# A change to a kernel

A Trainium2 kernel in Tile. Each change is traced through the code before it is run; then its result is given, and at the end why.

## The inputs

From the reference program:

~~~python
D_MODEL = 2048
BATCH = 1
SEQ = 256
DEPTH = 1
HEAD_DIM = 64
N_Q_HEADS = 16
N_KV_HEADS = 2
GQA_GROUP = N_Q_HEADS // N_KV_HEADS
ATTN_WIDTH = N_Q_HEADS * HEAD_DIM
KV_WIDTH = N_KV_HEADS * HEAD_DIM
WINDOW = 128
BLOCK = 128
MIX_WIDTH = D_MODEL
CONV_WIDTH = MIX_WIDTH - ATTN_WIDTH
CONV_GROUP_SIZE = 64
N_CONV_GROUPS = CONV_WIDTH // CONV_GROUP_SIZE
CONV_KERNEL = 31
IN_WIDTH = ATTN_WIDTH + 2 * KV_WIDTH + 2 * CONV_WIDTH
D_FF = 5632
LN_EPS = 1e-5
DEEPNORM_ALPHA = (2.0 * DEPTH) ** 0.25
DEEPNORM_BETA = (8.0 * DEPTH) ** -0.25
ATTN_SCALE = 1.0 / math.sqrt(HEAD_DIM)
kernel_name = "hymba_swa_sink_conformer_conv_macaron_deepnorm"
_drawn_inputs = setup_inputs
def setup_inputs(seed: int = 0) -> dict:
    key = jax.random.key(seed)
    ks = jax.random.split(key, 24)
    L = DEPTH
    nrm = lambda k, shape, s: jax.random.normal(k, shape, jnp.float32) * s
    gain = lambda k, n: 1.0 + nrm(k, (L, n), 0.02)
    return {
        "x": nrm(ks[0], (BATCH, SEQ, D_MODEL), 1.0),
        "ffn1_w_gate": nrm(ks[1], (L, D_MODEL, D_FF), D_MODEL ** -0.5),
        "ffn1_w_up": nrm(ks[2], (L, D_MODEL, D_FF), D_MODEL ** -0.5),
        "ffn1_w_down": nrm(ks[3], (L, D_FF, D_MODEL), D_FF ** -0.5 * DEEPNORM_BETA),
        "ln1_g": gain(ks[4], D_MODEL),
        "ln1_b": nrm(ks[5], (L, D_MODEL), 0.02),
        "w_in": nrm(ks[6], (L, D_MODEL, IN_WIDTH), D_MODEL ** -0.5),
        "b_in": nrm(ks[7], (L, IN_WIDTH), 0.02),
        "attn_sinks": nrm(ks[8], (L, N_Q_HEADS), 0.5),
        "conv_dw_w": nrm(ks[9], (L, CONV_KERNEL, CONV_WIDTH), CONV_KERNEL ** -0.5),
        "conv_dw_b": nrm(ks[10], (L, CONV_WIDTH), 0.02),
        "conv_ln_g": gain(ks[11], CONV_WIDTH),
        "conv_ln_b": nrm(ks[12], (L, CONV_WIDTH), 0.02),
        "w_out": nrm(ks[13], (L, MIX_WIDTH, D_MODEL), MIX_WIDTH ** -0.5 * DEEPNORM_BETA),
        "b_out": nrm(ks[14], (L, D_MODEL), 0.02),
        "ln2_g": gain(ks[15], D_MODEL),
        "ln2_b": nrm(ks[16], (L, D_MODEL), 0.02),
        "ffn2_w_gate": nrm(ks[17], (L, D_MODEL, D_FF), D_MODEL ** -0.5),
        "ffn2_w_up": nrm(ks[18], (L, D_MODEL, D_FF), D_MODEL ** -0.5),
        "ffn2_w_down": nrm(ks[19], (L, D_FF, D_MODEL), D_FF ** -0.5 * DEEPNORM_BETA),
        "ln3_g": gain(ks[20], D_MODEL),
        "ln3_b": nrm(ks[21], (L, D_MODEL), 0.02),
    }
def setup_inputs(seed=0):
    import zlib
    import numpy as np
    out = dict(_drawn_inputs(seed))
    spreads = {}
    factors = {'ln1_g': 2.81,
     'b_in': 6.866,
     'attn_sinks': 48.72,
     'conv_dw_b': 6.252,
     'conv_ln_g': 102.507,
     'conv_ln_b': 102.192,
     'b_out': 29.601,
     'ln2_g': 2.712,
     'ln2_b': 2.874,
     'ln3_g': 23.669,
     'ln3_b': 22.844,
     'ln1_b': 5.714}
    for name, (base, spread) in spreads.items():
        noise = np.random.default_rng([zlib.crc32(name.encode()), seed]).standard_normal(out[name].shape)
        drawn = base * np.exp(spread * noise) if base else spread * noise
        out[name] = __import__('jax').numpy.asarray(drawn.astype(out[name].dtype))
    for name, factor in factors.items():
        out[name] = (out[name] * factor).astype(out[name].dtype)
    return out
~~~

## The kernel

This version passes the check below. Parts that the changes do not touch are left out, as marked.

~~~python
import math
from contextlib import ExitStack
import concourse.bass as bass
import concourse.tile as tile
from concourse import mybir
from concourse._compat import with_exitstack
from concourse.masks import make_identity
F32 = mybir.dt.float32
F32R = mybir.dt.float32r
BF16 = mybir.dt.bfloat16
I32 = mybir.dt.int32
AF = mybir.ActivationFunctionType
ALU = mybir.AluOpType
AX = mybir.AxisListType
PSUM = bass.MemoryType.PSUM
P = 128
D = 2048
S = 256
DFF = 5632
KT = D // P
JT = DFF // P
PARTS = ((0, 16), (16, 32), (32, 44))
KINDS = ("SCCSCCCC", "SCCSCCCC", None)
BLOCKS = {"S": 7, "C": 4}
UP = (
    ((2, "C"), (3, "C"), (0, "S"), (4, "C"), (1, "S"), (5, "C"), (6, "C"), (7, "C")),
    ((0, "S"), (2, "C"), (3, "C"), (1, "S"), (4, "C"), (5, "C"), (6, "C"), (7, "C")),
)
SUMMED = (0, 1)
JG = 2
NC_ = D // 512
HD = 64
NT = 8
CK = 31
ALPHA = 2.0 ** 0.25
SCALE = 1.0 / math.sqrt(HD)
EPS = 1e-5
NEG = -1e30
RSQRT_SEED = float(0x5F3759DF)
RAW_BUFS = 4
RING = 8
LEAD = 7
SKEW = 6
BEHIND = 7
AHEAD = 1.2
PACE = 0.64
LAST = 8
BC = 6
ORDER = "ccqqccqqccqqcc"
CAP = 1.6
FILL = 4.0
CONV_AT = (1, 3, 1)
HB = 5
TURNS = 4
WARM = 15
POOL_FIRST = (2, 3)
POOL_SPLITS = range(8, 76)
ZB = 5
LN_AT = (
    {0: "z0 z1 z2 z3", 5: "t0 t1 | s0 s1", 6: "l t2 t3 | s2", 7: "l | s3", 8: "l", 9: "l"},
    {0: "z0 z1", 1: "l", 2: "l z2 z3", 3: "w", 6: "t0 t1 | s0", 7: "l t2 t3 | s1", 8: "l | s2", 9: "l | s3", 10: "l"},
)
ATT = ((1, 1, 3, 3, 6, 8, 9), (1, 2, 4, 4, 6, 8, 9))
ENGINES = {getattr(mybir.EngineType, e) for e in ("PE", "DVE", "Activation", "Pool", "SP")}
class Steps:
    def __init__(self, nc, pool, sources, head, pooled, xT, x_raw, xcat):
        self.nc, self.pool, self.sources, self.head, self.pooled = nc, pool, sources, head, pooled
        self.xT, self.x_raw, self.xcat = xT, x_raw, xcat
        self.loaded = self.open = self.whole = self.done = self.used = self.now = 0
        self.jobs, self.ready, self.pending, self.sets = [], {}, [], 0
        self.later, self.background, self.backlog = [], None, 0.0
        self.paced, self.soon = False, []
        self.most = len(sources)
        n = KT // 2
        self.order = [g * n + t for t in range(TURNS) for g in range(2)]
        self.order += [g * n + t for g in range(2) for t in range(TURNS, n)]
    def get_x(self, k0, nk):
        k = slice(k0, k0 + nk)
        src = self.xT[k0 // 2].rearrange("p (k n) -> p k n", k=2)
        self.nc.sync.dma_start(self.x_raw[:, k], src)
        self.jobs.append((None, self.x_raw[:, k], self.xcat[:, k]))
    def get(self, raw, n, at, width):
        src = self.sources[n][:, at : at + width] if n >= 4 else self.head[n, at // 512]
        self.nc.sync.dma_start(raw[:, at : at + width], src)
        self.jobs.append((n, raw[:, at : at + width], at))
    def raw(self):
        n = self.loaded
        self.loaded += 1
        self.open += 1
        return self.pool.tile([P, 1024], F32, tag="raw", name=f"raw{n}", bufs=RAW_BUFS)
# ... lines 91 to 111 left out
    def load_set(self, n):
        raws = [self.raw(), self.extra.tile([P, 1024], F32, tag="rawx", name=f"rawx{n}", bufs=2)]
        self.sets += 1
        self.loaded += 3
        for raw, src in zip(raws, self.sources[n][0]):
            self.nc.sync.dma_start(raw, src)
        for i, work in enumerate((self.zeroth, self.first, self.second, self.third)):
            self.jobs.append((n + i, raws, work))
    def upper(self, n, raw):
        pair = [self.pool.tile([P, 1024], F32R, tag=t, name=f"{t}{n}", bufs=RING) for t in ("hi", "lo")]
        raw = raw if isinstance(raw, list) else [raw]
# ... lines 123 to 126 left out
        def lower():
            for x_, hi, lo in parts:
                self.nc.vector.tensor_tensor(out=lo, in0=x_, in1=hi.bitcast(F32), op=ALU.subtract)
            self.vector(1.14 if len(raw) * w == 1024 else 0.6)
            self.ready[n] = pair
            while self.whole in self.ready:
                self.whole += 1
        return lower
    def flush(self, most=9):
        while most > 0 and self.pending:
            self.pending.pop(0)()
            most -= 1
    def sub(self, out, a, b):
        self.nc.vector.tensor_tensor(out=out, in0=a, in1=b, op=ALU.subtract)
        self.vector(0.6)
    def zeroth(self, n, raws):
        zero = self.upper(n, raws[0])
        self.flush()
        raws.append(zero)
    def first(self, n, raws):
        a, b = ([r[:, :512], r[:, 512:]] for r in raws[:2])
        t = [self.act.tile([P, 512], F32, tag="bc", name=f"sum{n}", bufs=BC) for _ in range(2)]
        raws.append(t)
        self.sub(t[0], b[0], a[0])
        self.sub(t[1], b[1], t[0])
        self.pending = [raws[2], self.upper(n, t)]
    def second(self, n, raws):
        b = [raws[1][:, :512], raws[1][:, 512:]]
        self.sub(b[0], b[1], b[0])
        self.pending.append(self.upper(n, raws[1]))
        self.flush(1)
    def third(self, n, raws):
        a1 = raws[0][:, 512:]
        self.sub(a1, a1, raws[3][1])
        three = self.upper(n, a1)
        self.flush(1)
        def ended():
            three()
            self.open -= 1
            self.sets -= 1
            self.load()
        self.pending.append(ended)
    def split(self):
        nc = self.nc
        if not self.jobs:
            return self.flush()
        n, raw, at = self.jobs.pop(0)
        if callable(at):
            at(n, raw)
            self.load()
        elif n is None:
            nc.scalar.copy(at[:, :, 0, :], raw)
            nc.vector.tensor_tensor(out=at[:, :, 1, :], in0=raw, in1=at[:, :, 0, :].bitcast(F32), op=ALU.subtract)
        elif self.paced and raw.shape[1] == 1024:
            lower = self.upper(n, raw)
            self.flush()
            self.jobs.pop(0)
            def ended():
                lower()
                self.open -= 1
                self.load()
            self.pending.append(ended)
        else:
            if n not in self.ready:
                self.ready[n] = [
                    self.pool.tile([P, 1024], F32R, tag=t, name=f"{t}{n}", bufs=RING) for t in ("hi", "lo")
                ]
            cols = slice(at, at + raw.shape[1])
            hi, lo = (t[:, cols] for t in self.ready[n])
            nc.scalar.copy(hi, raw)
            self.flush()
            eng = nc.gpsimd if n in self.pooled else nc.vector
            eng.tensor_tensor(out=lo, in0=raw, in1=hi.bitcast(F32), op=ALU.subtract)
            if eng is nc.vector:
                self.vector(1.16, 1.3)
            if cols.stop == 1024:
                self.whole = n + 1
        while self.jobs and self.jobs[0][0] == "free":
            self.jobs.pop(0)
            self.open -= 1
            self.load()
    def ahead(self, most):
        while most > 0 and self.jobs:
            n = self.jobs[0][0]
            if n is not None and n >= min(self.used + LEAD, self.done + RING, self.most):
                self.flush(most)
                break
            self.split()
            most -= 1
    def can(self):
        n = self.jobs[0][0] if self.jobs else None
        return bool(self.jobs) and (n is None or n < min(self.used + LEAD, self.done + RING, self.most))
    def pace(self, us, ending=False):
        self.tensor(us)
        while self.backlog < AHEAD and not ending:
            more = self.can() or self.pending
            if self.soon and (not more or self.whole - self.used >= 3):
                self.soon.pop(0)()
            elif self.can():
                self.split()
            elif self.pending:
                self.flush(1)
            else:
                break
    def drain(self):
        while self.soon:
            self.soon.pop(0)()
    def take(self):
        n = self.used
        self.used += 1
        while n >= self.whole:
            if self.pending:
                self.flush(1)
            else:
                self.split()
        return self.ready.pop(n)
    def release(self):
        self.done += 1
    def until(self, n=None):
        self.most = len(self.sources) if n is None else self.used + n
    def at(self, delay, work, after=False):
        self.later.append((self.now + delay, after, work))
    def vector(self, us, ready=0.0):
        self.backlog = max(self.backlog, ready) + us
    def tensor(self, us):
        self.backlog = max(0.0, self.backlog - us)
    def tick(self, us):
        self.tensor(us)
        if self.background is not None:
            self.background()
    def step(self, us=2.6):
        self.now += 1
        self.tensor(us)
        for after in (False, True):
            due = [x for x in self.later if x[0] <= self.now and x[1] == after]
            self.later = [x for x in self.later if not (x[0] <= self.now and x[1] == after)]
            for x in due:
                x[2]()
            if not after and not self.paced:
                self.drain()
                self.ahead(2)
        if self.background is not None:
            self.background()
@with_exitstack
# ... lines 271 to 273 left out
):
    nc = tc.nc
    const = ctx.enter_context(tc.tile_pool(name="const", bufs=1))
    small = ctx.enter_context(tc.tile_pool(name="small", bufs=4))
    wpool = ctx.enter_context(tc.tile_pool(name="wpool", bufs=1))
    act = ctx.enter_context(tc.tile_pool(name="act", bufs=1))
    dram = ctx.enter_context(tc.tile_pool(name="dram", bufs=2, space=bass.MemoryType.DRAM))
    psA = ctx.enter_context(tc.tile_pool(name="psA", bufs=2, space=PSUM))
    psB, psC = (ctx.enter_context(tc.tile_pool(name=n, bufs=2, space=PSUM)) for n in ("psB", "psC"))
    xcat = act.tile([P, KT, 2, S], F32R, tag="xcat", name="xcat0")
    sources = []
    def add_set(kind, both):
        sources.extend(both if kind == "C" else [(both, n) for n in range(4)])
    def down_order(n):
        half = n // 2
        order = [(c, t) for c in range(NC_) for t in range(half)]
        if n <= NT:
            return order
        return sorted(order, key=lambda x_: (x_[0] // 2, x_[0] < 2 and x_[1] >= half - 2, x_[0], x_[1]))
    def add_ffn(wu, wd):
        for (j0, j1), kinds in zip(PARTS, KINDS):
# ... lines 295 to 318 left out
    xt = act.tile([P, 2, D], F32, tag="xt", name="xt")
    st = Steps(nc, wpool, sources, head, pooled, xT, xt.rearrange("p b (k n) -> p (b k) n", n=S), xcat)
    st.load()
    ones = act.tile([P, 1024], BF16, tag="z", name="ones", bufs=ZB)
    nc.vector.memset(ones[:, :256], 1.0)
    idle = psA.tile([P, 2, 512], F32, tag="gu", name="idle")
    for _ in range(WARM):
        nc.tensor.matmul(idle[:, 0, :256], ones[:, :P], ones[:, :256], start=True, stop=True)
    ident = const.tile([P, P], F32, name="ident")
    make_identity(nc, ident)
    mask = const.tile([P, 3 * P], BF16, name="mask")
# ... lines 330 to 335 left out
    bias = const.tile([P, 26], F32, name="bias")
    cw_sb = const.tile([P, NT, CK], F32, name="cw_sb")
    cp_sb = const.tile([P, 3, NT], F32, name="cp_sb")
    psink = const.tile([P, NT, 2, 2], F32, name="psink")
    nsink = const.tile([P, NT, 2, 2], F32, name="nsink")
    def load_constants():
        nc.sync.dma_start(bias, b_in)
        nc.sync.dma_start(cw_sb, cw)
        nc.sync.dma_start(cp_sb, cpar)
        nc.sync.dma_start(
            psink, sinks.rearrange("t b h -> (t b h)").partition_broadcast(P).rearrange("p (t b h) -> p t b h", t=NT, b=2)
        )
        nc.gpsimd.tensor_scalar(out=nsink, in0=psink, scalar1=-1.0, scalar2=None, op0=ALU.mult)
        nc.gpsimd.tensor_scalar(out=bias[:, 18:], in0=bias[:, 18:], scalar1=0.5, scalar2=None, op0=ALU.mult)
        nc.gpsimd.tensor_scalar(out=cw_sb, in0=cw_sb, scalar1=0.5, scalar2=None, op0=ALU.mult)
    def load_tokens(b):
        nc.sync.dma_start(xt[:, b], x[b * P : (b + 1) * P, :])
        st.at(4, lambda: nc.scalar.mul(xt[:, b], xt[:, b], ALPHA))
    def row_chunk(r, c, name):
        t = act.tile([P, 512], F32, tag="bc", name=name, bufs=BC)
        nc.sync.dma_start(t, rows[r, c * 512 : (c + 1) * 512].partition_broadcast(P))
        return t
    waiting = []
    def settle():
        if waiting:
            waiting.pop(0)()
    def evacuate(ps, b, c, factor, stats, stay=False, at=0):
        width = ps.shape[1]
        x_ = xt[:, b, c * 512 + at : c * 512 + at + width]
        y = ps if stay else x_
        nc.vector.scalar_tensor_tensor(out=y, in0=ps, scalar=factor, in1=x_, op0=ALU.mult, op1=ALU.add)
        st.vector(0.66, 0.3)
        if stats is not None:
            settle()
            w = 512 * NC_ // stats[b].shape[1]
            for g in range(0, width, w):
                nc.vector.bn_stats(out=stats[b][:, (512 * c + at + g) // w, :], in_=y[:, g : g + w])
    def new_stats(name, parts=1):
        tiles = [small.tile([P, NC_ * (1 + b), 6], F32, tag=f"st{b}", name=f"{name}{b}", bufs=1) for b in range(2)]
        return [t[:, : NC_ * (parts if b else 1)] for b, t in enumerate(tiles)]
    def rsqrt(var, y, between=()):
        v = small.tile([P, 1], F32, tag="rs_v", name="rs_v")
        w = small.tile([P, 1], F32, tag="rs_w", name="rs_w")
        t = small.tile([P, 1], F32, tag="rs_t", name="rs_t")
# ... lines 380 to 390 left out
    def norm_to_features(b, stats, par, gcol, xc):
# ... lines 392 to 394 left out
        def turn(c):
            if c % 2 == 0:
                tps.append(psA.tile([P, 2, 4, P], F32, tag="gu", name=f"tp{b}_{c}"))
            tp = tps[c // 2][:, c % 2]
            for k in range(4):
                nc.tensor.transpose(tp[:, k], zs[c][:, k * P : (k + 1) * P], ident)
        def scale(c):
            tp = tps[c // 2][:, c % 2]
            k4, cols = slice(4 * c, 4 * c + 4), slice(b * P, (b + 1) * P)
            full = zs[c].rearrange("p (k n) -> p k n", k=4)
            for k in range(4):
                g, be = (lnp[:, gcol + n, 4 * c + k : 4 * c + k + 1] for n in range(2))
                nc.scalar.activation(full[:, k], tp[:, k], AF.Identity, scale=g, bias=be)
            nc.scalar.copy(xc[:, k4, 0, cols], full)
            waiting.append(lambda: nc.vector.tensor_tensor(
                out=xc[:, k4, 1, cols], in0=full, in1=xc[:, k4, 0, cols].bitcast(F32), op=ALU.subtract
            ))
        def centre(c):
            zs[c] = act.tile([P, 512], F32, tag="z", name=f"z{b}_{c}", bufs=ZB)
            nc.vector.scalar_tensor_tensor(
                out=zs[c], in0=xt[:, b, c * 512 : (c + 1) * 512], scalar=mv[:, 0:1],
                in1=rp.to_broadcast([P, 512]), op0=ALU.subtract, op1=ALU.mult,
            )
        parts = {"z": centre, "t": turn, "s": scale, "l": lambda c: settle(), "w": lambda c: st.until()}
        if b == 0:
            st.until(behind)
        nc.vector.bn_aggr(out=mv, in_=stats[b].rearrange("p c s -> p (c s)"))
        rsqrt(mv[:, 1:2], r, waiting)
        rp = (psB, psC)[b].tile([P, 512], F32, tag="acc", name=f"rp{b}")[:, 0:1]
        nc.vector.tensor_copy(rp, r)
        for at, plan in LN_AT[b].items():
            at += behind - SKEW if b == 1 and at >= SKEW else 0
            for late, names in enumerate(plan.split("|")):
                for name in names.split():
                    work = lambda part=parts[name[0]], c=int(name[1:] or 0): part(c)
                    work() if at == 0 else st.at(at, work, late == 1)
    def residuals(par, row, more, eng, start, every):
        def scale():
            for b in range(2):
                nc.vector.tensor_scalar(
                    out=par[:, b, 3:4], in0=par[:, b, 2:3], scalar1=ALPHA, scalar2=None, op0=ALU.mult
                )
                nc.vector.tensor_scalar(
                    out=par[:, b, 1:2], in0=par[:, b, 0:1], scalar1=par[:, b, 3:4], scalar2=-1.0,
                    op0=ALU.mult, op1=ALU.mult,
                )
        st.at(start, scale)
        for c in range(NC_):
            at = start + 1 + c * every
            def get(c=c, at=at):
                g, be = row_chunk(row, c, f"rg{row}_{c}"), row_chunk(row + 1, c, f"rb{row}_{c}")
                bo = row_chunk(more, c, f"ro{row}_{c}") if more is not None else None
                ys = [xt[:, b, c * 512 : (c + 1) * 512] for b in range(2)]
                def on(out, a, b_, op):
                    def work():
                        eng.tensor_tensor(out=out, in0=a, in1=b_, op=op)
                        if eng is nc.vector:
                            st.vector(0.6)
                    return (lambda: st.soon.append(work)) if st.paced else work
                work = [lambda: nc.scalar.mul(be, be, ALPHA)]
                if more is not None:
                    work.append(on(be, be, bo, ALU.add))
                for b in range(2):
                    work.append(lambda b=b: nc.scalar.activation(
                        ys[b], ys[b], AF.Identity, scale=par[:, b, 3:4], bias=par[:, b, 1:2]
                    ))
# ... lines 461 to 464 left out
    def norm_to_rows(b, stats, par, gb, store, kept):
# ... lines 466 to 469 left out
        def parts(c):
            at = 0
            for y in ins[c]:
                yield y, slice(at, at + y.shape[1])
                at += y.shape[1]
        def scaled(c):
            for y, cols in parts(c):
                nc.vector.scalar_tensor_tensor(
                    out=y, in0=y, scalar=mv[:, 0:1], in1=gb[c][0][:, cols], op0=ALU.subtract, op1=ALU.mult
                )
        def last(c):
            for y, cols in parts(c):
                nc.vector.scalar_tensor_tensor(
                    out=ys[c][:, cols], in0=y, scalar=r, in1=gb[c][1][:, cols], op0=ALU.mult, op1=ALU.add
                )
            store(b, c, ys[c], nc.sync)
        if b == 0:
            scaled(0)
            rsqrt(mv[:, 1:2], r, [lambda c=c: scaled(c) for c in range(1, NC_)])
        else:
            s = small.tile([P, 1], F32, tag="rs_v", name="rs_s")
            w = small.tile([P, 1], F32, tag="rs_w", name="rs_w")
            t = small.tile([P, 1], F32, tag="rs_t", name="rs_t")
            y = small.tile([P, 1], F32, tag="rs_y", name="rs_y")
# ... lines 494 to 511 left out
    def mm3(ps, s_hi, s_lo, m_hi, m_lo, start, stop):
        nc.tensor.matmul(ps, s_hi, m_hi, start=start, stop=False)
        nc.tensor.matmul(ps, s_hi, m_lo, start=False, stop=False)
        nc.tensor.matmul(ps, s_lo, m_hi, start=False, stop=stop)
    def block(x_, k, b):
        return x_[:, k, b * P : (b + 1) * P] if x_.shape[2] == S else x_[:, 2 * k + b]
    def token_mm(ps, lhs, k0, t, nk, b, w):
        for q in range(2):
            k = 2 * t + q
            x_ = [block(y, k0 + k, b) for y in lhs]
            n = slice(q * 512, (q + 1) * 512)
            mm3(ps, *x_, w[0][:, n], w[1][:, n], k == 0, k == nk - 1)
    def token_mm_part(ps, lhs, t, nk, b, w, low):
        for q in range(2):
            k = 2 * t + q
            at = (slice(None), k, slice(b * P, (b + 1) * P))
            n = slice(q * 512, (q + 1) * 512)
            if low:
                nc.tensor.matmul(ps, lhs[1][at], w[0][:, n], start=False, stop=k == nk - 1)
            else:
                nc.tensor.matmul(ps, lhs[0][at], w[0][:, n], start=k == 0, stop=False)
                nc.tensor.matmul(ps, lhs[0][at], w[1][:, n], start=False, stop=False)
    def token_group(xc, skew):
        lhs = (xc[:, :, 0, :], xc[:, :, 1, :])
        ps = [(psB, psC)[b].tile([P, 512], F32, tag="acc", name=f"grp{b}") for b in range(2)]
        held = []
# ... lines 538 to 558 left out
    def first_groups(xc, done, begun):
        lhs = (xc[:, :, 0, :], xc[:, :, 1, :])
        both = [[p.tile([P, 512], F32, tag="acc", name=f"grp{b}") for b, p in enumerate((psB, psC))]]
        gu = psA.tile([P, 2, 512], F32, tag="gu", name="grp")
# ... lines 563 to 596 left out
    def begin(ps, lhs, w):
        for i, (x_, y) in enumerate(((0, 0), (1, 0), (0, 1))):
            for b in range(2):
                nc.tensor.matmul(
                    ps[b], lhs[x_][:, 0, b * P : (b + 1) * P], w[y][:, :512], start=i == 0, stop=False
                )
    def tokens_by_pairs(lhs, k0, nk, factor):
        half = nk // 2
        for c in range(NC_):
            sums = [psB.tile([P, 512], F32, tag="acc", name=f"acc{b}") for b in range(2)]
# ... lines 607 to 620 left out
    def tokens_by(lhs, k0, nk, factor, stats, finish, kept=None, lag=0):
# ... lines 622 to 624 left out
        held, sums, halves = [], {}, []
        for n, (c, t) in enumerate(order):
            if t == 0:
                sums[c] = [psB.tile([P, 512], F32, tag="acc", name="acc0")]
                if kept is not None and c in (1, 2):
                    gu = psA.tile([P, 2, 512], F32, tag="gu", name="acc1")
                    sums[c].append(gu[:, 0])
                    halves.append(gu[:, 1, :256])
                else:
                    sums[c].append(psC.tile([P, 512], F32, tag="acc", name="acc1"))
                if kept is not None and c > 0:
                    kept[1, c] = [sums[c][1]] if c < NC_ - 1 else halves
            w = st.take()
# ... lines 638 to 642 left out
            while len(held) > behind:
                c1, t1, w1 = held.pop(0)
                token_mm(sums[c1][1], lhs, k0, t1, nk, 1, w1)
                st.release()
            if t == half - 1 and not held:
                evacuate(sums[c][1], 1, c, factor, stats, kept is not None and c > 0)
            if n == len(order) - 1 and skew:
                finish(0)
            st.step()
        for n, (c, t, w) in enumerate(held):
            if kept is not None and n == skew - 2:
                for h, ps in enumerate(halves):
                    for _, t, w in held[n:]:
# ... lines 656 to 664 left out
                break
            ends = kept is not None and n == skew - 3
            token_mm(sums[c][1], lhs, k0, t, 2 * t + 2 if ends else nk, 1, w)
            if ends:
                evacuate(sums[c][1], 1, c, factor, None)
            st.release()
            if t == half - 1:
                evacuate(sums[c][1], 1, c, factor, stats, kept is not None and c > 0)
            if n == skew - 1:
                finish(1)
            st.step()
    def by_sums(kinds, blocks, out, shared):
        one, seven = (p.tile([P, 512], F32, tag="acc", name="sum") for p in (psB, psC))
        mid = psA.tile([P, 2, 512], F32, tag="gu", name="sum")
        two, four = (p.tile([P, 512], F32, tag="acc", name="sum") for p in (psB, psC))
        end = psA.tile([P, 2, 512], F32, tag="gu", name="sum")
        bank = {1: one, 7: seven, 5: mid[:, 0], 6: mid[:, 1], 2: two, 4: four, 3: end[:, 0], 0: end[:, 1]}
        final = kinds.rindex("S")
        uses = {k: kinds.count("S") for k in (1, 5, 6, 7)}
        uses |= {k: kinds.count("S") + 2 * kinds.count("C") for k in (2, 3, 4)} | {0: 2 * kinds.count("C")}
        left, ending = dict(uses), [False]
        def product(k, x_, w, half):
            cols = slice(half * 512, (half + 1) * 512)
            left[k] -= 1
            mm3(bank[k], *x_, w[0][:, cols], w[1][:, cols], left[k] == uses[k] - 1, left[k] == 0)
            st.pace(PACE, ending[0])
        for n, kind in enumerate(kinds):
            if kind == "S":
                at = lambda name, n=n: blocks(n, name)
                u = [st.take() for _ in range(2)]
                product(1, at("11"), u[0], 0)
                product(5, at("S1"), u[1], 0)
                product(6, at("S2"), u[1], 1)
                u.append(st.take())
                product(7, at("S3"), u[2], 0)
                st.step(0)
                product(2, at("12"), u[0], 1)
                st.release()
                st.release()
                u.append(st.take())
                product(4, at("22"), u[3], 0)
                product(3, at("S4"), u[2], 1)
                st.release()
                st.release()
                if n == final:
                    st.drain()
                    shared(bank)
                st.step(0)
                continue
            for i, (p, q) in enumerate(((2, 4), (3, 0))):
                w = st.take()
                for k, row, at in ((p, "1", (0, i)), (q, "2", (1, i))):
                    ending[0] = n == len(kinds) - 1 and k in (3, 0)
                    for half in range(2):
                        product(k, blocks(n, row + "12"[half]), w, half)
                    if n == len(kinds) - 1 and i == 0:
                        out(at, bank[k])
                if n == len(kinds) - 1 and i == 1:
                    for k, at in ((p, (0, i)), (q, (1, i))):
                        out(at, bank[k])
                st.release()
                st.step(0)
    def down_by_sums(hh, hl, kinds, factor):
# ... lines 728 to 732 left out
        def blocks(t, name):
            n = firsts[t] + places[kinds[t]].index(name)
            return hh[:, n], hl[:, n]
        for c in range(0, NC_, 2):
            ys = {(i, j): xt[:, 1 - i, (c + j) * 512 : (c + j + 1) * 512] for i in range(2) for j in range(2)}
            def add(out, ps, other):
                nc.vector.scalar_tensor_tensor(out=out, in0=ps, scalar=factor, in1=other, op0=ALU.mult, op1=ALU.add)
                st.vector(0.62, 0.3)
            def plus(y, t):
                nc.vector.tensor_tensor(out=y, in0=y, in1=t, op=ALU.add)
                st.vector(0.6)
            def shared(bank, ys=ys):
                tmp = [act.tile([P, 512], F32, tag="z", name="part", bufs=ZB) for k in range(4)]
                nc.scalar.mul(tmp[0], bank[1], factor)
                add(tmp[1], bank[6], tmp[0])
                add(tmp[3], bank[5], tmp[1])
                add(ys[1, 1], bank[5], ys[1, 1])
                add(tmp[2], bank[7], tmp[1])
                for n, (at, k) in enumerate((((0, 0), 0), ((0, 1), 3), ((1, 0), 2), ((1, 1), 2))):
                    st.soon.append(lambda y=ys[at], t=tmp[k]: plus(y, t))
            by_sums(kinds, blocks, lambda at, ps, ys=ys: add(ys[at], ps, ys[at]), shared)
    def ffn(xc, tag, skew, begun, prepare, finish, kept=None):
        with tc.tile_pool(name=f"ffn{tag}", bufs=2) as pool:
            st.extra, st.act = pool, act
            lhs = (xc[:, :, 0, :], xc[:, :, 1, :])
            xs = pool.tile([P, len(SUMMED), 2, 4, P], F32R, tag="xs", name="xs", bufs=1)
            def sums_of(n):
                k = 2 * SUMMED[n]
                full = act.tile([P, 2, 2, P], F32, tag="z", name="full", bufs=ZB)
                part = act.tile([P, 4, P], F32, tag="z", name="sums", bufs=ZB)
                both = [x_[:, k : k + 2].bitcast(F32) for x_ in lhs]
                nc.vector.tensor_tensor(
                    out=full.rearrange("p k b n -> p k (b n)"), in0=both[0], in1=both[1], op=ALU.add
                )
                block_sums(part, [full[:, 0, 0], full[:, 0, 1], full[:, 1, 0], full[:, 1, 1]])
                nc.scalar.copy(xs[:, n, 0], part)
                nc.vector.tensor_tensor(out=xs[:, n, 1], in0=part, in1=xs[:, n, 0].bitcast(F32), op=ALU.subtract)
            def block_sums(out, x_):
                for o, y, z, op in (
                    (out[:, 0], x_[0], x_[2], ALU.add), (out[:, 2], x_[1], x_[0], ALU.subtract),
                    (out[:, 1], out[:, 0], x_[1], ALU.subtract), (out[:, 3], x_[3], out[:, 1], ALU.subtract),
                ):
                    nc.vector.tensor_tensor(out=o, in0=y, in1=z, op=op)
                    st.vector(0.2)
            def up_blocks(t, name):
                if name[0] == "S":
                    return [xs[:, SUMMED.index(t), i, int(name[1]) - 1] for i in range(2)]
                k, b = 2 * t + int(name[1]) - 1, 2 - int(name[0])
                return [x_[:, k, b * P : (b + 1) * P] for x_ in lhs]
            for part, ((j0, j1), kinds) in enumerate(zip(PARTS, KINDS)):
# ... lines 783 to 785 left out
                hh, hl = (pool.tile([P, count, P], F32R, tag=t, name=f"{t}{part}", bufs=1) for t in ("hh", "hl"))
                gated = []
                def gate(g, b, ps, sl):
                    if not gated:
                        gated.append(pool.tile([P, 4, 4, 2, 32], F32, tag="ht", name="ht"))
                    f = slice(2 * (g % 2), 2 * (g % 2) + 2)
                    sides = [x_.rearrange("p (f j n) -> p f j n", f=2, j=4) for x_ in (sl, ps[:, JG * P :])]
                    nc.vector.tensor_tensor(out=gated[0][:, f, :, b], in0=sides[0], in1=sides[1], op=ALU.mult)
                    st.vector(0.33)
                def group(g, ps):
                    for b in range(2):
                        sl = act.tile([P, JG * P], F32, tag="z", name="sl", bufs=ZB)
                        nc.scalar.activation(sl, ps[b][:, : JG * P], AF.Silu)
                        gate(g, b, ps[b], sl)
                    if g % 2:
                        turn(g // 2, gated.pop())
                def turn(g, ht, hh=hh, hl=hl, kinds=kinds):
                    hr = pool.tile([P, 4, 2 * P], F32, tag="ht", name="hr")
                    nc.vector.transpose(hr.rearrange("p f n -> p (f n)"), ht.rearrange("p f j b n -> p (f j b n)"))
                    st.vector(1.25)
                    far = dram.tile([4, 32, 4, 2 * P], F32, tag="far", name="far")
                    for t in range(4):
                        nc.gpsimd.dma_start(far[:, :, t].rearrange("f r n -> r f n"), hr[32 * t : 32 * t + 32])
                    hf = pool.tile([P, 8 * P], F32, tag="ht", name="hf")
                    nc.gpsimd.dma_start(hf, far.rearrange("f r t n -> (f r) (t n)"))
                    def parted(at, src):
                        hi, lo = (x_[:, at : at + src.shape[1]] for x_ in (hh, hl))
                        if len(src.shape) == 4:
                            hi, lo = (x_.rearrange("p k (t i) -> p k t i", t=4) for x_ in (hi, lo))
                        nc.scalar.copy(hi, src)
                        nc.vector.tensor_tensor(out=lo, in0=src, in1=hi.bitcast(F32), op=ALU.subtract)
                        st.vector(src.shape[1] * 0.13 + 0.08)
                    def split(hf, t):
                        full = hf.rearrange("p (t k i) -> p k t i", t=4, k=8)
                        if kinds is None:
                            return parted(8 * g + 4 * t, full[:, 4 * t : 4 * t + 4])
                        kind = kinds[2 * g + t]
                        at = sum(BLOCKS[k] for k in kinds[: 2 * g + t])
                        some = full[:, 4 * t : 4 * t + 4]
                        if kind == "C":
                            return parted(at, some)
                        sums = act.tile([P, 4, P], F32, tag="z", name="sums", bufs=ZB)
                        view = sums.rearrange("p k (t i) -> p k t i", t=4)
                        block_sums(view, [some[:, k] for k in range(4)])
                        parted(at, some[:, 1:])
                        parted(at + 3, sums)
                    st.at(6, lambda: st.soon.extend([lambda t=t: split(hf, t) for t in range(2)]))
                def pair(g, ups):
                    tmp, places = [], {(0, 0): 0, (0, 1): 2, (1, 0): 1, (1, 1): 3}
                    def add(out, ps, other):
                        nc.vector.tensor_tensor(out=out, in0=ps, in1=other, op=ALU.add)
                        st.vector(0.62, 0.3)
                    def shared(bank):
                        tmp.extend(act.tile([P, 512], F32, tag="z", name="part", bufs=ZB) for k in range(4))
                        nc.scalar.copy(tmp[0], bank[1])
                        add(tmp[1], bank[6], tmp[0])
                        add(tmp[2], bank[5], tmp[1])
                        add(tmp[1], bank[7], tmp[1])
                        add(tmp[3], bank[5], tmp[1])
                    def out(at, ps):
                        y = tmp[places[at]]
                        add(y, ps, y)
                        nc.scalar.activation(y[:, : JG * P], y[:, : JG * P], AF.Silu)
                    def gates():
                        for at, k in places.items():
                            gate(g + at[1], 1 - at[0], tmp[k], tmp[k][:, : JG * P])
                        turn((g - j0 // JG) // 2, gated.pop())
                    by_sums("".join(kind for _, kind in ups), lambda n, name: up_blocks(ups[n][0], name), out, shared)
                    st.at(1, lambda: st.soon.insert(0, gates))
                g = j0 // JG
                if part == 0:
                    if xc is xcat:
                        first_groups(xc, group, lambda: [
                            st.at(2 * m + 1, lambda m=m: sums_of(m), True) for m in range(len(SUMMED))
                        ])
                        begun()
                    else:
                        group(0, token_group(xc, skew))
                        begun()
                        for m in range(len(SUMMED)):
                            st.at(2 * m + 2, lambda m=m: sums_of(m), True)
                        group(1, token_group(xc, 0))
                    g = 2
                st.paced = True
                while g < j1 // JG:
                    pair(g, UP[g > 2])
                    g += 2
                if kinds is not None:
                    down_by_sums(hh, hl, kinds, 0.5)
                    continue
                st.paced = False
                st.at(6, lambda: prepare(pool))
                stats = new_stats(f"st{tag}", 1 if kept is None else 2)
                tokens_by((hh, hl), 0, n, 0.5, stats, lambda b: finish(b, stats), kept)
    def params(name):
        return small.tile([P, 2, 4], F32, tag=name, name=name, bufs=1)
    lnp = const.tile([P, 4, KT], F32, name="lnp")
    const.tile([P, 40], F32, name="fill")
    def begun1():
        load_constants()
        nc.sync.dma_start(lnp, ln_cols)
        for b in range(2):
            st.at(24 + 8 * b, lambda b=b: load_tokens(b))
    x1 = act.tile([P, KT, 2, S], F32R, tag="xcat", name="xcat1")
    par1, par2, par3 = params("par1"), params("par2"), params("par3")
    ffn(xcat, "1", 0, begun1, lambda pool: None, lambda b, s: norm_to_features(b, s, par1, 0, x1))
    x2 = mixer(tc, nc, locals())
    rows3, kept = [], {}
    eps = small.tile([P, 1], F32, tag="eps", name="eps", bufs=1)
    nc.gpsimd.memset(eps, EPS)
    def prepare3(pool):
        nc.scalar.activation(small.tile([P, 1], F32, tag="rs_v", name="rs_s"), eps, AF.Sqrt)
        for c in range(NC_):
            g = act.tile([P, 512], F32, tag="z", name=f"g3{c}", bufs=ZB)
            nc.sync.dma_start(g, rows[5, c * 512 : (c + 1) * 512].partition_broadcast(P))
            rows3.append((g, row_chunk(6, c, f"b3{c}")))
    def store(b, c, y, queue):
        queue.dma_start(out[b * P : (b + 1) * P, c * 512 : (c + 1) * 512], y)
    ffn(
        x2, "2", BEHIND, lambda: residuals(par2, 3, None, nc.vector, 12,10), prepare3,
        lambda b, s: norm_to_rows(b, s, par3, rows3, store, kept), kept,
    )
def mixer(tc, nc, env):
    act, small, st = env["act"], env["small"], env["st"]
# ... lines 910 to 914 left out
    with tc.tile_pool(name="mix", bufs=1) as pool:
        mh = pool.tile([P, 2 * NT, S], F32R, name="mh")
        ml = pool.tile([P, 2 * NT, S], F32R, name="ml")
        cv = pool.tile([P, NT, S], F32, name="cv")
        bk = act.tile([P, 512], F32, tag="bc", name="bk", bufs=BC)
        nc.sync.dma_start(bk, env["b_tok"].partition_broadcast(P))
        grp = env["token_group"](x1, SKEW)
        kvq = pool.tile([P, 2, 512], F32, name="kvq")
        kT = pool.tile([P, S], F32, name="kT")
        qTs = {t: pool.tile([P, S], F32, tag="qT", name="qT", bufs=3) for t in range(2)}
# ... lines 925 to 927 left out
        def turn_first():
            tq = psA.tile([P, 2, 512], F32, tag="gu", name="tq")
# ... lines 930 to 938 left out
            for i in range(2):
                st.at(1, lambda i=i: attend(i))
        st.at(1, turn_first)
        env["residuals"](env["par1"], 0, 2, nc.gpsimd, 3, 8)
        def features(ps):
            for half in range(2):
                w = st.take()
                for narrow in range(2):
                    for q in range(8):
# ... lines 948 to 951 left out
                        else:
                            nc.tensor.matmul(ps, w[0][:, n], x1[:, k], start=k == 0, stop=False)
                        if q == 4 and not narrow:
                            st.tick(1.13)
                st.release()
                if half == 0:
                    st.step(1.64)
        def joined(ps, out, bias_col=None):
            part = pool.tile([P, S], F32, tag="sg", name="part", bufs=2)
            nc.scalar.copy(part, ps[:, S:])
            taps(FILL)
            if bias_col is None:
                nc.vector.tensor_tensor(out=out, in0=ps[:, :S], in1=part, op=ALU.add)
            else:
                nc.vector.scalar_tensor_tensor(
                    out=out, in0=ps[:, :S], scalar=bias_col, in1=part, op0=ALU.add, op1=ALU.add
                )
            st.vector(0.45, 0.9)
        hcs = [pool.tile([P, CK - 1 + S], F32, name=f"hc{i}") for i in range(HB)]
# ... lines 971 to 973 left out
        def start(lane, i, hc, taps_, ends):
            acc = psC.tile([P, 512], F32, tag="acc", name="conv")[:, :S]
            last = len(taps_) - 1 if ends else None
            lane.extend((k, n == 0, n == last, i, hc, acc) for n, k in enumerate(taps_))
            return acc
        def fill(lane, other):
            if todo:
                i, hc = todo.pop(0)
                starts.append(i)
                start(lane, i, hc, range(CK), True)
            elif len(starts) == NT and len(other) > 3:
                half = [x_[0] for x_ in other[:-1]][len(other) // 2 :]
                i, hc = other[0][3:5]
                other[:] = [x_ for x_ in other if x_[0] not in half]
                acc = start(lane, i, hc, half, False)
                starts.append(lambda: nc.vector.tensor_tensor(out=cv[:, i], in0=acc, in1=cv[:, i], op=ALU.add))
        def taps(cap=CAP):
            for lane, other in zip(lanes, lanes[::-1]):
                if not lane:
                    fill(lane, other)
            active = [lane for lane in lanes if lane]
            while active and st.backlog < cap:
                for lane in active:
                    tap(*lane.pop(0))
                st.vector((0.52, 0.82)[len(active) - 1])
                active = [lane for lane in active if lane]
            if not any(lanes) and len(starts) > NT:
                starts.pop()()
        def tap(k, first, last, i, hc, acc):
            out, x_, w = cv[:, i] if last else acc, hc[:, k : k + S], cw_sb[:, i, k : k + 1]
            if not first:
                nc.vector.scalar_tensor_tensor(out=out, in0=x_, scalar=w, in1=acc, op0=ALU.mult, op1=ALU.add)
            elif k == 0:
                nc.vector.tensor_scalar(
                    out=out, in0=x_, scalar1=w, scalar2=cp_sb[:, 0, i : i + 1], op0=ALU.mult, op1=ALU.add
                )
            else:
                nc.vector.tensor_scalar(out=out, in0=x_, scalar1=w, scalar2=None, op0=ALU.mult)
        def gate(i, ps):
            sg = pool.tile([P, S], F32, tag="sg", name="sg", bufs=2)
            joined(ps, ps[:, :S])
            nc.scalar.activation(sg, ps[:, :S], AF.Tanh, bias=bias[:, 18 + i : 19 + i], scale=0.5)
            return sg
        def glu(i, ps, sg):
            hc = hcs[i % HB]
            joined(ps, ps[:, :S], bias[:, 10 + i : 11 + i])
            nc.vector.scalar_tensor_tensor(
                out=hc[:, CK - 1 :], in0=sg, scalar=1.0, in1=ps[:, :S], op0=ALU.add, op1=ALU.mult
            )
            st.vector(0.42)
            todo.append((i, hc))
        spans = [slice(0, P), slice(P, 3 * P)]
        def attend(i):
            qT = qTs.pop(i)
            sc = psA.tile([P, 2, 512], F32, tag="gu", name="sc")
# ... lines 1029 to 1034 left out
            nm = small.tile([P, 2, 2], F32, tag="nm", name="nm")
            sm = small.tile([P, 2, 2], F32, tag="sm", name="sm")
            pr = pool.tile([P, 2, 3 * P], F32, tag="pr", name="pr", bufs=2)
            pT = pool.tile([P, 2, 3 * P], F32, tag="pT", name="pT", bufs=2)
# ... lines 1039 to 1055 left out
            def exps():
                for h in range(2):
                    for b in range(2):
                        nc.scalar.activation(
                            pr[:, h, spans[b]], sc[:, h, spans[b]], AF.Exp, bias=nm[:, b, h : h + 1], scale=SCALE,
                            accum_out=sm[:, b, h : h + 1],
                        )
                nc.scalar.activation(se, sk, AF.Exp)
            def shares():
                nc.vector.tensor_tensor(out=sm, in0=se, in1=sm, op=ALU.add)
                nc.vector.reciprocal(sm, sm)
                st.vector(0.4, 0.5)
            def divide():
                for h in range(2):
                    for b in range(2):
                        nc.scalar.mul(pr[:, h, spans[b]], pr[:, h, spans[b]], sm[:, b, h : h + 1])
            def turn():
                tp = psA.tile([P, 2, 512], F32, tag="gu", name="tp")
                for h in range(2):
                    for n in range(3):
                        nc.tensor.transpose(
                            tp[:, h, n * P : (n + 1) * P], pr[:, h, n * P : (n + 1) * P], ident
                        )
                nc.scalar.copy(pT, tp[:, :, : 3 * P])
                st.tensor(0.7)
                tps.append(tp)
            def values():
                o = tps[0][:, :, 3 * P :]
                st.tensor(0.9)
                rows = [slice(h * HD, (h + 1) * HD) for h in range(2)]
                for n, (ob, vb, start, stop) in enumerate(((0, 0, True, True), (1, 0, True, False), (1, 1, False, True))):
                    for h, r in enumerate(rows):
                        nc.tensor.matmul(o[r, ob], v[vb][:, r], pT[:, h, n * P : (n + 1) * P], start=start, stop=stop)
            def keep():
                o = tps[0][:, :, 3 * P :]
                m = [x_[:, i].rearrange("p (b n) -> p b n", b=2) for x_ in (mh, ml)]
                nc.scalar.copy(m[0], o)
                nc.vector.tensor_tensor(out=m[1], in0=o, in1=m[0].bitcast(F32), op=ALU.subtract)
                st.vector(0.4, 1.0)
# ... lines 1095 to 1098 left out
        st.background = taps
        nconv, nq = 0, 2
        for kind in ORDER:
            ps = psB.tile([P, 512], F32, tag="acc", name=f"in_{kind}")
            features(ps)
            if kind == "c":
                sg = gate(nconv, ps)
                st.step(1.13)
                ps = psB.tile([P, 512], F32, tag="acc", name="in_a")
# ... lines 1108 to 1110 left out
            else:
                qTs[nq] = pool.tile([P, S], F32, tag="qT", name="qT", bufs=3)
                joined(ps, qTs[nq], bias[:, nq : nq + 1])
                st.at(4 - 2 * (nq % 2), lambda i=nq: attend(i))
                nq += 1
            st.step(1.13)
        while st.later and any(x_[0] - st.now < 12 for x_ in st.later):
            st.step(0)
        def channel_norm(b):
            tk = psA.tile([P, 2, 512], F32, tag="gu", name="tk")
            cst = small.tile([P, 2, 6], F32, tag="cst", name="cst")
            mv = small.tile([P, 2], F32, tag="mv", name=f"cmv{b}")
            r = small.tile([P, 1], F32, tag="cr", name=f"cr{b}")
# ... lines 1124 to 1127 left out
            def normed():
                for c in range(2):
                    nc.vector.bn_stats(out=cst[:, c], in_=tk[:, c])
                nc.vector.bn_aggr(out=mv, in_=cst.rearrange("p c s -> p (c s)"))
                env["rsqrt"](mv[:, 1:2], r)
                for c in range(2):
                    nc.vector.tensor_scalar(
                        out=cv[:, 4 * c : 4 * c + 4, blk[b]], in0=tk[:, c].rearrange("p (i n) -> p i n", i=4),
                        scalar1=mv[:, 0:1], scalar2=r, op0=ALU.subtract, op1=ALU.mult,
                    )
            def swish():
                zt = psA.tile([P, 2, 512], F32, tag="gu", name="zt")
                for i in range(NT):
                    nc.tensor.transpose(zt[:, i // 4, (i % 4) * P : (i % 4 + 1) * P], cv[:, i, blk[b]], ident)
                for c in range(2):
                    sw = act.tile([P, 4, P], F32, tag="z", name="sw", bufs=ZB)
# ... lines 1144 to 1154 left out
        def conv_end():
            if any(lanes) or todo:
                return taps()
            st.background = None
            channel_norm(0)
            st.at(CONV_AT[2], lambda: channel_norm(1))
        st.background = conv_end
        env["tokens_by_pairs"]((mh, ml), 0, NT, 1.0)
        while st.background is not None:
            st.step()
        while any(x_[0] - st.now < 8 for x_ in st.later):
            st.step()
        stats = env["new_stats"]("stm")
        x2 = act.tile([P, KT, 2, S], F32R, tag="xcat", name="xcat2")
        tokens_by(
            (mh, ml), NT, NT, 1.0, stats, lambda b: env["norm_to_features"](b, stats, env["par2"], 2, x2), lag=1
        )
    return x2
# ... lines 1173 to 1176 left out
    def cols(w, n):
        return halves(w.reshape(KT, P, n, P).transpose(2, 1, 0, 3).reshape(n, P, KT * P))
    def halves(w):
        return w.reshape(w.shape[:-1] + (2, 1024)).swapaxes(-2, -3)
    def rows_of(w):
        n = w.shape[0] // (4 * P)
        m = w.shape[1] // 512
        return w.reshape(n, 4, P, m, 512).transpose(3, 0, 2, 1, 4).reshape(m, n, P, 2048)
    def steps_of(w):
        return halves(rows_of(w))
    def turned(w):
        return w.reshape(JT // 4, 4, 4, 32, D).swapaxes(1, 2).reshape(DFF, D)
    def up(g, u):
        both = [w.reshape(D, JT // JG, 1, JG * P) for w in (g, u)]
        return steps_of(np.concatenate(both, axis=2).reshape(D, 2 * DFF))
# ... lines 1192 to 1232 left out
def kernel(**inputs):
# ... lines 1234 to 1238 left out
    for name, a in _layout(inputs).items():
        a = np.ascontiguousarray(a)
        arrays[f"in_{name}"] = a
        args.append(nc.dram_tensor(f"in_{name}", a.shape, mybir.dt.from_np(a.dtype), kind="ExternalInput").ap())
    args.append(nc.dram_tensor("out_0", (S, D), F32, kind="ExternalOutput").ap())
# ... lines 1244 to 1249 left out
~~~

## The check

Each version is built for the chip and then run in the instruction-level simulator with its race detector on. The run must end, and the outputs must be finite and agree with the reference within bounds. A version can fail by a data race, a semaphore race, a deadlock, NaN or inf, wrong values, a read of memory that it has not written, or a refusal by the build. The simulator fills memory that was never written with NaN and refuses most reads of bytes that still belong to an earlier tile. Tile gives a tile its slot at its first write; tiles of one tag take their slots in the order in which the code first writes them, while other ready work may be reordered; a deadlock over slots is found when the kernel is built.

## Change 1, to the kernel above

~~~diff
--- before.py
+++ after.py
@@ -23,10 +23,10 @@
 KINDS = ("SCCSCCCC", "SCCSCCCC", None)
 BLOCKS = {"S": 7, "C": 4}
 UP = (
-    ((2, "C"), (3, "C"), (0, "S"), (4, "C"), (1, "S"), (5, "C"), (6, "C"), (7, "C")),
-    ((0, "S"), (2, "C"), (3, "C"), (1, "S"), (4, "C"), (5, "C"), (6, "C"), (7, "C")),
+    ((3,'C'),(4,'C'),(0,'S'),(5,'C'),(1,'S'),(6,'C'),(2,'S'),(7,'C')),
+    ((0,'S'),(3,'C'),(4,'C'),(1,'S'),(5,'C'),(2,'S'),(6,'C'),(7,'C')),
 )
-SUMMED = (0, 1)
+SUMMED = (0, 1, 2)
 JG = 2
 NC_ = D // 512
 HD = 64
@@ -44,6 +44,7 @@
 BEHIND = 7
 AHEAD = 1.2
 PACE = 0.64
+STOCK = 1
 LAST = 8
 BC = 6
 ORDER = "ccqqccqqccqqcc"
@@ -220,7 +221,7 @@
         self.tensor(us)
         while self.backlog < AHEAD and not ending:
             more = self.can() or self.pending
-            if self.soon and (not more or self.whole - self.used >= 3):
+            if self.soon and (not more or self.whole - self.used >= STOCK):
                 self.soon.pop(0)()
             elif self.can():
                 self.split()
@@ -851,7 +852,7 @@
                             gate(g + at[1], 1 - at[0], tmp[k], tmp[k][:, : JG * P])
                         turn((g - j0 // JG) // 2, gated.pop())
                     by_sums("".join(kind for _, kind in ups), lambda n, name: up_blocks(ups[n][0], name), out, shared)
-                    st.at(1, lambda: st.soon.insert(0, gates))
+                    st.at(1, gates)
                 g = j0 // JG
                 if part == 0:
                     if xc is xcat:
~~~

### Trace

1. The diff, hunk by hunk.
 - `UP`: each order now has three "S" pairs (0, 1, 2) and five "C". This moves the weight order, the `xs` reads and the last-S point of `by_sums`.
 - `SUMMED = (0, 1, 2)`: `xs` becomes `[P, 3, 2, 4, P]`, with a third `sums_of` using tag `z`.
 - `STOCK = 1`: new name. In `pace`, `soon` work may be popped with one ready weight instead of three.
 - `st.at(1, gates)`: gates run inside `step` and no longer pass through `soon`. They touch `z`, `ht` and `far`.

2. Space. `xs` grows from 8192 to 12288 bytes. The ffn pool holds `rawx` 8192, `xs` 12288, `hh`/`hl` 2 x 38 x 512 = 38912 and `ht` 8192, or 67584 in all. The mix pool, under the same outer pools but never open with ffn, holds `mh`/`ml` 32768, `cv` 8192, `kvq` 4096, `kT` 1024, `qT` 3072, `hc` 5 x 1152 = 5760 (1144 each, padded), `sg` 2048 and `pr`/`pT` 12288: 69248. The mixer is still the larger, so the growth fits.

3. Who writes `xs[:, 2]`? In ffn2, `st.at(2 * m + 2, ...)` gives steps 2, 4, 6, and `token_group` follows; its stepping is partly left out. Even with no steps there, UP[0] reads pair 2 at item 6, after six items of two `step(0)` each: 12 steps. Pairs 0 and 1 are read after 4 and 8 steps, against due steps 2 and 4. In ffn1 the steps are 1, 3, 5. All writes are traced before the reads.

4. Is `xcat` k = 4, 5 present for ffn1's third sum? `order` runs t0g0, t0g1, t1g0, t1g1, t2g0, so step 5, if the steps count from the start of `first_groups`, is where the t = 2 weights are used. The callback is `after`, following that step's work. The body of `first_groups` is left out; the printed pattern 2m+1 matches the turns, and a later call only adds margin.

5. Product counts. For three S and five C, banks 1, 5, 6, 7 get 3 products; banks 2, 3, 4 get 3 + 10 = 13; bank 0 gets 10. S adds one product to each of 1 to 7, and C adds two to each of 2, 4, 3, 0. `left` reaches zero exactly, so start and stop land on the first and last product. `rindex("S")` is 6 or 5, and `shared` creates `tmp` before the first `out` at item 7.

6. Weight order. An S set has 4 sources and a C has 2, so a pair of groups takes 22 instead of 20. By `by_sums`, S takes four and C two, matching. The UP use in `add_ffn` is left out. The first S stays at item 2, so no ffn2 set moves earlier, ahead of `st.extra`. S sets are at least as far apart as the old S, C, S.

7. Can `gates` now leave `hh` late? Last pair before `down_by_sums`: gates run at step 1 and `turn` queues the splits for step 7. Items 0, 1, 2 take steps 1 to 6; step 7 falls inside item 3, the last S, where `st.drain()` emits them. The last turn feeds items 6 and 7, so it is in time. In the last part, unpaced steps drain at step 7; sorted order does t = 0..3 for c = 0 and 1 first, so t = 4 comes ninth.

8. Slots of `z`. `shared` holds 4 of 5. Splits from the previous gates enter at step 7, while the last S drains at step 11 or later, before `shared` allocates. The next gates run at the first step of the next `by_sums`, before another `shared`. `sums_of`, needing two slots, is due before the first `shared`. `prepare3` takes four at step 6, after gates at step 1. No cycle.

9. Slots of `ht` (2). `ht`, `hr` and `hf` rotate; `hf` is read by splits drained before the next gates. DRAM `far` is tracked by the framework. Closed.

10. Slots of `bc` (6) in ffn2. Each S set takes 2 until `third`; residuals take 2 per chunk every 10 steps. More S loads the vector engine, so `soon` may wait for a drain. Assuming `token_group` steps once per t, chunks at pair-1 step 15 and pair-2 step 9 could overlap: 4 tiles, plus one set of 2, makes 6. That is tight but within the six; the limits in `load` and the end of `residuals` are left out.

11. `STOCK`. Popping earlier keeps `soon` in FIFO order; a starved `take` still calls `flush` or `split`. Each pop shortens a finite list, so `pace` ends.

12. Numbers. Another Winograd pair adds some fp32 cancellation, with the hi/lo split retained; this should be small.

13. Weighing: no fault is certain. The riskiest new access is the third `xs` row, closed by the due step 5 or 6 against item 6 of UP[0]; next is `bc` pressure, which may only just fit. The forecast is a pass.

Verdict before the run: it passes the check (chance of passing: 75 in 100).

### Result

The version passed the check.

## Why change 1 passed

A near version deadlocked:

~~~text
DeadlockException: Deadlock detected!
Tile hr_1483 (needed by I-1484, InstStreamTranspose from kernel.py::804) is waiting for a slot of tag 'ht' of pool 'ffn1' (bufs=2); all of that tag's slots are held by hf_1118, ht_1478.
Tile raw81_1508 (needed by I-1509, InstDMACopy from kernel.py::84) is waiting for a slot of tag 'raw' of pool 'wpool' (bufs=4); all of that tag's slots are held by raw77_1390, raw78_1402, raw79_1455, raw80_1470.
If the tiles on a line above must be live at the same time, raise bufs= for their tag or give some of them another tag.
  line 1244, in kernel: with tile.TileContext(nc) as tc:
~~~

From that version to this one:

~~~diff
--- before.py
+++ after.py
@@ -25,5 +25,5 @@
 UP = (
     ((3,'C'),(4,'C'),(0,'S'),(5,'C'),(1,'S'),(6,'C'),(2,'S'),(7,'C')),
-    ((0,"S"),(3,"C"),(1,"S"),(4,"C"),(2,"S"),(5,"C"),(6,"C"),(7,"C")),
+    ((0,'S'),(3,'C'),(4,'C'),(1,'S'),(5,'C'),(2,'S'),(6,'C'),(7,'C')),
 )
 SUMMED = (0, 1, 2)
@@ -45,4 +45,5 @@
 AHEAD = 1.2
 PACE = 0.64
+STOCK = 1
 LAST = 8
 BC = 6
@@ -221,5 +222,5 @@
         while self.backlog < AHEAD and not ending:
             more = self.can() or self.pending
-            if self.soon and (not more or self.whole - self.used >= 3):
+            if self.soon and (not more or self.whole - self.used >= STOCK):
                 self.soon.pop(0)()
             elif self.can():
@@ -852,5 +853,5 @@
                         turn((g - j0 // JG) // 2, gated.pop())
                     by_sums("".join(kind for _, kind in ups), lambda n, name: up_blocks(ups[n][0], name), out, shared)
-                    st.at(1, lambda: st.soon.insert(0, gates))
+                    st.at(1, gates)
                 g = j0 // JG
                 if part == 0:
~~~

The weakest place is the two-slot `ht` tag: `ht`, `hr` and `hf` rotate through it, and the old `hf` stays live until both its `split` calls are traced.

In the near version `st.soon.insert(0, gates)` puts the next gates ahead of any splits still queued. Its second order has its last S at item 4, so `drain` comes after step 9. Gates held back until then would make their splits due at step 15. With `>= 3` those could still be queued when the next pair's gates go to the front at its step 1. Then the new `ht` takes one slot, the old `hf` keeps the other, and `hr` has none. The message shows this: `hr_1483` waits, with slots held by `hf_1118, ht_1478`. The exact step of overtaking is likely, since no trace of `soon` is printed. The wait of `raw81_1508` is likely a consequence.

Here `st.at(1, gates)` runs the gates at step 1. Their splits enter `soon` at step 7 and are drained at the last S at the latest: after step 11 in a pair of the second order, and after step 7 itself in `down_by_sums`. The first order, whose last S drains after step 13, serves only the first pair (`UP[g > 2]`), which no gates of a pair precede. Unpaced steps drain them too. The old `hf` therefore gets its readers before the next `ht`. `STOCK = 1` only makes earlier pops more likely. The rule is the code's two slots, and the message confirms it.

On a chip. No chip run of this version is shown, and a pass in the simulator leaves that open.

The trace in hindsight. Step 9 decided it: "`hf` is read by splits drained before the next gates", resting on the timing in steps 7 and 8. The cause is right, though the danger of gates overtaking splits in `soon` was not named.

Step 8 is false in one case: "the last S drains at step 11 or later". That holds for the two `UP` orders, but in `down_by_sums` the last S of `SCCSCCCC` is item 3, which drains after step 7, as step 7 of the trace has it. The splits are still in the list by then.

Steps 4, 6 and 10 rested on left-out lines (`first_groups`, `add_ffn`, `load`, `residuals`), and step 10 also on an assumed stepping of `token_group`. The pass settles that these did not fail in the check.

To carry over. When deferred work is reordered or its pair order changed, count at which step the queued readers of a rotating tile are emitted, and check that they come before the next writers of the same two-slot tag, at every block that follows.
